# A change to a kernel

A Trainium2 kernel in raw Bass. Each change is traced through the code before it is run; then its result is given, and at the end why.

## The inputs

From the reference program:

~~~python
D_MODEL = 1024
BATCH = 1
SEQ = 256
DEPTH = 1
DEC_BATCH = 8
DEC_SEQ = 1
PAST_LEN = 2048
PAGE_SIZE = 128
CONV_DIM = D_MODEL
CONV_W = 3
HEAD_DIM = 64
N_HEADS = D_MODEL // HEAD_DIM
N_KV = max(N_HEADS // 8, 1)
GROUP = N_HEADS // N_KV
WINDOW = 128
ATTN_BLOCK = 128
ATTN_SCALE = HEAD_DIM ** -0.5
N_BUCKETS = 32
MAX_DISTANCE = 128
NEG_INF = -1e30
N_EXPERTS = 32
TOP_K = 4
D_EXPERT = D_MODEL
SWIGLU_ALPHA = 1.702
SWIGLU_LIMIT = 7.0
MOE_BLOCK = 128
EPS = 1e-5
IN_SPLITS = (CONV_DIM, CONV_DIM, CONV_DIM, N_HEADS * HEAD_DIM, N_KV * HEAD_DIM, N_KV * HEAD_DIM, D_MODEL, D_MODEL)
IN_DIM = sum(IN_SPLITS)
kernel_name = 'hybrid_shortconv_swa_moe_step'
_drawn_inputs = setup_inputs
def setup_inputs(seed: int = 0) -> dict:
    key = jax.random.key(seed)
    ks = jax.random.split(key, 24)
    def nrm(k, shape, s):
        return jax.random.normal(k, shape, jnp.float32) * s
    win_buf = min(WINDOW, PAST_LEN)
    return {
        'x_prompt': nrm(ks[0], (BATCH, SEQ, D_MODEL), 1.0),
        'x_sample': nrm(ks[1], (DEC_BATCH, DEC_SEQ, D_MODEL), 1.0),
        'state_conv': nrm(ks[2], (DEPTH, DEC_BATCH, CONV_W - 1, CONV_DIM), 1.0),
        'cache_k_win': nrm(ks[3], (DEPTH, DEC_BATCH, win_buf, N_KV, HEAD_DIM), 1.0),
        'cache_v_win': nrm(ks[4], (DEPTH, DEC_BATCH, win_buf, N_KV, HEAD_DIM), 1.0),
        'rel_bias': nrm(ks[5], (N_BUCKETS, N_HEADS), 0.5),
        'attn_norm_w': 1.0 + nrm(ks[6], (DEPTH, D_MODEL), 0.01),
        'w_in': nrm(ks[7], (DEPTH, D_MODEL, IN_DIM), D_MODEL ** -0.5),
        'conv_w': nrm(ks[8], (DEPTH, CONV_W, CONV_DIM), CONV_W ** -0.5),
        'q_norm_w': 1.0 + nrm(ks[9], (DEPTH, HEAD_DIM), 0.01),
        'k_norm_w': 1.0 + nrm(ks[10], (DEPTH, HEAD_DIM), 0.01),
        'sinks': nrm(ks[11], (DEPTH, N_HEADS), 0.5),
        'w_out': nrm(ks[12], (DEPTH, D_MODEL, D_MODEL), D_MODEL ** -0.5),
        'ffn_norm_w': 1.0 + nrm(ks[13], (DEPTH, D_MODEL), 0.01),
        'w_router': nrm(ks[14], (DEPTH, D_MODEL, N_EXPERTS), D_MODEL ** -0.5),
        'b_router': nrm(ks[15], (DEPTH, N_EXPERTS), 0.01),
        'w_up': nrm(ks[16], (DEPTH, N_EXPERTS, D_MODEL, 2 * D_EXPERT), D_MODEL ** -0.5),
        'b_up': nrm(ks[17], (DEPTH, N_EXPERTS, 2 * D_EXPERT), 0.01),
        'w_down': nrm(ks[18], (DEPTH, N_EXPERTS, D_EXPERT, D_MODEL), D_EXPERT ** -0.5),
        'b_down': nrm(ks[19], (DEPTH, N_EXPERTS, D_MODEL), 0.01),
    }
def setup_inputs(seed=0):
    import zlib
    import numpy as np
    out = dict(_drawn_inputs(seed))
    spreads = {}
    factors = {'q_norm_w': 8.0,
     'k_norm_w': 4.485,
     'sinks': 41.36,
     'b_up': 8.0,
     'b_down': 8.0,
     'b_router': 2.928}
    for name, (base, spread) in spreads.items():
        noise = np.random.default_rng([zlib.crc32(name.encode()), seed]).standard_normal(out[name].shape)
        drawn = base * np.exp(spread * noise) if base else spread * noise
        out[name] = __import__('jax').numpy.asarray(drawn.astype(out[name].dtype))
    for name, factor in factors.items():
        out[name] = (out[name] * factor).astype(out[name].dtype)
    return out
~~~

## The kernel

This version passes the check below. Parts that the changes do not touch are left out, as marked.

~~~python
from contextlib import ExitStack
import numpy as np
import concourse.bass as bass
from concourse import mybir
from concourse.alu_op_type import AluOpType as ALU
F32 = mybir.dt.float32
BF16 = mybir.dt.bfloat16
I32 = mybir.dt.int32
ACT = mybir.ActivationFunctionType
AX = mybir.AxisListType
D = 1024
SEQ, DEC = 256, 8
NT = SEQ + DEC
KT = D // 128
HD, NKV, GROUP = 64, 2, 8
# ... lines 16 to 19 left out
NE, TOPK = 32, 4
# ... lines 21 to 24 left out
TOK = [(0, 128), (128, 128), (256, DEC)]
CAP = 64
PASSES = -(-NT // CAP)
PAIRS = NE // 2
SLOTS = 6
SLOT = 4096
W_IN_CHUNKS, W_OUT_CHUNKS = 13, 2
FIRST_CHUNKS = W_IN_CHUNKS + W_OUT_CHUNKS
ROWS = 4
# ... lines 34 to 58 left out
def before(c, what="w"):
# ... lines 60 to 64 left out
C_ID, C_IOTA, C_SEL, C_BLK, C_TRI, C_ONE, C_BUCKET, C_N = 0, 128, 193, 227, 355, 483, 611, 739
# ... lines 66 to 83 left out
    tiles = [("k", 0, 0, 0), ("v", 0, 1, 0)]
# ... lines 85 to 127 left out
    after = {n: [] for n in range(len(TILES))}
# ... lines 129 to 133 left out
    for g, at in enumerate(((6, 7, 8, 9), (slot(3, 1), slot(3, 3), slot(3, 5), 14))):
# ... lines 135 to 194 left out
PRE_FILLS = _n
PAIR_FILLS = 10
FIRST_FILLS, LAST_FILLS, REGATHER = 6, 7, 4
PAIR_BASE = PRE_FILLS + FIRST_FILLS - PAIR_FILLS
MAIN_FILLS = PRE_FILLS + FIRST_FILLS + PAIR_FILLS * (PAIRS - 2) + LAST_FILLS
OVER_BASE = MAIN_FILLS + REGATHER - PAIR_FILLS * PAIRS
# ... lines 201 to 208 left out
def counts():
    full = d = a = g = units = 0
# ... lines 211 to 252 left out
    def __init__(self, sem, base=0):
        self.sem, self.n = sem, base
# ... lines 255 to 257 left out
def build(nc, x_prompt, x_sample, state_conv, cache_k, cache_v, rel_bias, attn_norm_w, w_in, conv_w, q_norm_w,
          k_norm_w, sinks, w_out, ffn_norm_w, w_router, b_router, w_up, b_up, w_down, b_down, consts,
          y_prompt, y_sample, conv_prompt, k_prompt, v_prompt, conv_sample, k_sample, v_sample):
    with ExitStack() as ctx:
        def sb(name, shape, dt=F32):
            return ctx.enter_context(nc.sbuf_tensor(name, shape, dt))
        def sem(name):
            return ctx.enter_context(nc.semaphore(name))
# ... lines 266 to 293 left out
        one = Area(0)
# ... lines 295 to 333 left out
        at = [BASE + n * SLOT for n in range(4)]
# ... lines 335 to 339 left out
        two = Area(at[2])
        aT = two.take(512).rearrange("p (r s) -> p r s", r=ROWS)
        y_pair = two.take(D)
# ... lines 343 to 351 left out
        gate_h = [gateT, y_parts.rearrange("p c d -> p (c d)").bitcast(F32)[:, 512:512 + SEQ + 32]]
        assert two.at <= at[3]
        two.at = at[3]
# ... lines 355 to 359 left out
        bias_down = two.take(D // 2).bitcast(BF16)
        sel = two.take(64).bitcast(BF16).rearrange("p (e s) -> p e s", e=2)
# ... lines 362 to 367 left out
        def unit(u):
            if u < SLOTS // 2:
                return ring[:, 2 * u:2 * u + 2, :].rearrange("p a n -> p (a n)")
            return area[:, at[0]:at[0] + 2 * SLOT]
# ... lines 372 to 408 left out
        ident = cst[:, C_ID:C_ID + 128]
        pA = ctx.enter_context(nc.psum_tensor("pA", [128, 2048], F32))
        pB = ctx.enter_context(nc.psum_tensor("pB", [128, 2, 512], F32))
# ... lines 412 to 426 left out
        ring_free = sem("ring_free")
# ... lines 428 to 436 left out
        misc_free = sem("misc_free")
# ... lines 438 to 511 left out
        y_ready = sem("y_ready")
        y_ready_dve = sem("y_ready_dve")
# ... lines 514 to 522 left out
        hn_parts = sem("hn_parts")
        last_piece = {(j, n): sem(f"last_piece{j}_{n}") for j, rows_ in LAST_ROWS.items() for n in range(len(rows_) - 1)}
        y_first = sem("y_first")
        early_free = sem("early_free")
# ... lines 527 to 532 stand in the diff
        stored = sem("stored")
        final_stored = sem("final_stored")
        HALF = NT // 2
        K2 = KT // 2
        t1, r1, w_, c_, s_ = (b.rearrange("p (a n) -> p a n", a=2) for b in (tmp[:, 0, :], tmp[:, 1, :], rt[:], kT, vT))
        bank_x, bank_y = pB[:, 0, 0:NT], pB[:, 1, 0:NT]
        bank_u, bank_v = pA[:, 1024:1024 + NT], pA[:, 1536:1536 + NT]
# ... lines 540 to 561 left out
            n, m = int(name[1]) - 1, int(name[2]) - 1
            t = TILES[2 + 4 * (c - 1)][3] + 2 * n
            return tiles[:, t:t + 2, HALF * m:HALF * m + HALF]
        def first_xs(n):
# ... lines 566 to 571 stand in the diff
            if c == 0:
                dst = ring[:, place(0), 0:2048].rearrange("p (k n) -> p k n", k=KT)
                return [(dst[:, k:k + 4], w[:, k:k + 4, KC_:KC_ + 256]) for k in (0, 4)]
# ... lines 575 to 586 left out
        def _(sp):
            sp.dma_start(x[:, 0, 0:512], x_prompt[0, 0:128, 0:512]).then_inc(x_loaded[0][0], 16)
            sp.dma_start(x[0:DEC, 2, :], x_sample.rearrange("b t d -> (b t) d")).then_inc(x_sample_loaded, 16)
            sp.dma_start(x[:, 0, 512:D], x_prompt[0, 0:128, 512:D]).then_inc(x_loaded[0][1], 16)
            for n, (dst, src) in enumerate(w_in_chunk(0)):
                sp.dma_start(dst, src).then_inc(kv_loaded[n], 16)
            for row, src in ((V_QN, q_norm_w), (V_KN, k_norm_w)):
                sp.dma_start(rows[row:row + 1, :].rearrange("a (h d) -> a h d", h=2),
                             bass.AP(src.tensor, src.offset, [[0, 1], [0, 2], [1, HD]])).then_inc(vecs_loaded, 16)
            sp.dma_start(rb[:], rel_bias).then_inc(rb_loaded, 16)
            for n, (dst, src) in enumerate(w_in_chunk(1)):
# ... lines 598 to 607 left out
            for c in range(2, FIRST_CHUNKS):
                if c in MOVED_BEFORE:
                    move_blocks(MOVED_BEFORE[c])
                if before(c):
                    sp.wait_ge(ring_free, before(c))
# ... lines 613 to 623 left out
            def rows_of(b, i):
                src = up[b // 2, b % 2, bass.ds(i, 1)] if b < UP_CHUNKS else down[b - UP_CHUNKS, bass.ds(i, 1)]
                return src.rearrange("a p n -> (a p) n")
            def whole(b, i, turn):
                u = UNIT[turn % UNITS_KEPT]
                sp.dma_start(unit(u), rows_of(b, i)).then_inc(unit_full[u], 16)
            def half(b, i, turn, h):
                u = UNIT[turn % UNITS_KEPT]
                f = slice(SLOT * h, SLOT * h + SLOT)
                sp.dma_start(unit(u)[:, f], rows_of(b, i)[:, f]).then_inc((unit_half, unit_full)[h][u], 16)
# ... lines 634 to 649 left out
            for j in FIRST_ORDER:
# ... lines 651 to 665 left out
                elif j == "8a":
                    sp.wait_ge(norm_sq, 3)
                    sp.wait_ge(stored, 16 * 11)
                    sp.dma_start(hn_flat[:, 0:2 * D], rows_of(4, 0)[:, 0:2 * D]).then_inc(first_loaded[8], 16)
                    continue
                elif j == "refill":
                    for n in range(4):
                        if n % 2:
                            sp.wait_ge(ring_free, HALF_FREED + n // 2)
                        else:
                            sp.wait_ge(first_free, n // 2 + 1)
                        sp.dma_start(unit(0)[:, D * n:D * n + D],
                                     rows_of(4, 0)[:, D * (n + 2):D * (n + 3)]).then_inc(first_loaded[8 + n // 2], 16)
                    sp.wait_ge(first_free, 3)
                    sp.dma_start(unit(0)[:, 4 * D:6 * D], rows_of(4, 0)[:, 6 * D:8 * D]).then_inc(first_loaded[9], 16)
                    sp.wait_ge(ring_free, FREED[1])
                    sp.dma_start(unit(0)[:, 6 * D:8 * D], rows_of(AHEAD // 2, 1)[:, 6 * D:8 * D]).then_inc(first_loaded[AHEAD], 16)
                    continue
                else:
                    sp.wait_ge(ring_free, max(c for what, c in RING if place(c, what) == FIRST_PLACE[j]) + 1)
                f = slice(SLOT * (j % 2), SLOT * (j % 2) + SLOT)
                sp.dma_start(first_place(j), rows_of(j // 2, 0)[:, f]).then_inc(first_loaded[j], 16)
            for b in range(PAIR_CHUNKS):
                for h in range(2):
                    if 2 * b + h == AHEAD:
                        sp.wait_ge(ring_free, FREED[9])
                        sp.dma_start(unit(0)[:, 4 * D:6 * D], rows_of(b, 1)[:, 4 * D:6 * D]).then_inc(unit_full[0], 16)
                        continue
                    if b < UNITS_KEPT:
                        sp.wait_ge(ring_free, FREED[2 + 2 * b + h if b < 3 else 9])
                    else:
                        j = 2 * (b - UNITS_KEPT) + h
                        if j in EARLY:
                            early(b, 1, b, h, j, PAIR1_FREED + j + 1)
                            continue
                        sp.wait_ge(ring_free, PAIR1_FREED + j + 1)
                    half(b, 1, b, h)
            for b in range(PAIR_CHUNKS):
                turn = PAIR_CHUNKS + b
                freed = turn - UNITS_KEPT
                for h in range(2):
                    j = 2 * freed + h
                    if j in EARLY:
                        early(b, 2, turn, h, j, PAIR1_FREED + j + 1)
                        continue
                    if freed < PAIR_CHUNKS:
                        sp.wait_ge(ring_free, PAIR1_FREED + j + 1)
                    elif h == 0:
                        sp.wait_ge(chunk_free, freed - PAIR_CHUNKS + 1)
                    else:
                        sp.wait_ge(ring_free, LOOP_FREED + freed + 1)
                    half(b, 2, turn, h)
            with sp.Fori(1, PAIRS // 2 - 1) as h:
                pair(h, 1, h * 2 + 1)
                pair(h + 1, 0, h * 2 + 2)
            for b in range(PAIR_CHUNKS):
                turn = 2 * PAIR_CHUNKS * (PAIRS // 2 - 1) + ODD + b
                sp.wait_ge(ring_free, LOOP_FREED + turn - UNITS_KEPT + 1)
                u = UNIT[turn % UNITS_KEPT]
                for h in range(2):
                    j = 2 * b + h
                    if j not in LAST_ROWS:
                        half(b, PAIRS - 1, turn, h)
                        continue
                    r = 0
# ... lines 731 to 736 stand in the diff
                for k, (m, h) in enumerate(OUTPUTS):
                    f = slice(512 * h, 512 * h + 512)
                    sp.wait_ge(misc_free, fills + k + 1)
                    sp.dma_start(y_prompt[0, 128 * m:128 * m + 128, f], x[:, m, f]).then_inc(final_stored, 16)
                sp.wait_ge(misc_free, fills + len(OUTPUTS) + 1)
                for q in range(4):
# ... lines 743 to 755 stand in the diff
                sp.dma_start(y_sample.rearrange("b t d -> (b t) d")[:, f],
# ... lines 757 to 770 stand in the diff
            for q in range(4):
                pool.dma_start(state_rows[32 * q:32 * q + 2 * DEC].rearrange("p (t r) -> p t r", r=32),
                               state_conv.rearrange("b j (t q r) -> q (b j) t r", q=4, r=32)[q]).then_inc(state_loaded, 16)
# ... lines 774 to 782 left out
            pool.dma_start(fnorm[:].rearrange("p (q r) -> p q r", r=ROWS),
                           ffn_norm_w.rearrange("(q p r) -> p q r", p=128, r=ROWS)).then_inc(fnorm_loaded, 16)
# ... lines 785 to 814 left out
            for last, new, out, out_s in ((v_last, v_new, v_prompt, v_sample), (k_last, k_new, k_prompt, k_sample)):
                to = out[0, 0].rearrange("(a s) h d -> s a (h d)", a=4)
                to_s = out_s[0, :, WIN - 1].rearrange("b h d -> b (h d)")
                for q in range(4):
                    f = slice(32 * q, 32 * q + 32)
                    pool.dma_start(to[:, :, f], last[f].rearrange("p (a r) -> p a r", a=4)).then_inc(kv_stored, 16)
# ... lines 821 to 852 left out
            for c in range(3):
                rows_ = slice(32 * c, 32 * c + 32)
# ... lines 855 to 860 left out
        def _(act):
# ... lines 862 to 873 left out
            def raw_columns(h):
                act.wait_ge(x_halves, 2 * h + 2)
                for k in range(4):
                    o = 1024 + 512 * h + 128 * k
                    ins = nc.scalar.activation(xw[:, 4 * h + k, 128:256], pA[:, o:o + 128], ACT.Copy,
# ... lines 879 to 892 left out
            for what, a in STEPS:
# ... lines 894 to 969 left out
                elif what == "norm":
                    width = WIDTH[UNITS[a][0]]
                    act.wait_ge(inverse_ready, a + 1)
                    for h in range(8):
                        ins = nc.scalar.activation(prob[:, h, 0:width], prob[:, h, 0:width], ACT.Copy, scale=stat[:, 40 + h:41 + h])
# ... lines 975 to 983 left out
                elif what == "s_exp":
                    act.wait_ge(sexp_in, 1)
                    for r in range(4):
                        row = s_prob[:, r // 2, r % 2]
# ... lines 988 to 990 left out
            for what, a in BRANCH:
                if what == "out":
# ... lines 993 to 999 left out
                    for h in ((0, 1) if a == 2 else (half,)):
# ... lines 1001 to 1003 left out
                        ins = nc.scalar.activation(hn[0:r, 2 if a else 0, f], x[0:r, a, f], ACT.Square,
                                                   accum_out=stat[0:r, 2 * a + h:2 * a + h + 1])
                    if h == 1:
                        ins.then_inc(norm_sq, 1)
                elif what == "half":
# ... lines 1009 to 1011 left out
                    ins = nc.scalar.activation(hn[:, 2, f], x[:, 1, f], ACT.Square, accum_out=stat[:, 3 + a:4 + a])
                    if a == 1:
                        ins.then_inc(norm_sq, 1)
# ... lines 1015 to 1028 left out
            for n in (1, 3):
                act.wait_ge(first_full, n + 1)
                f = slice(256 * n, 256 * n + 256)
                nc.scalar.activation(xrow[:, f], first_xs(n), ACT.Copy).then_inc(first_rows_act, 1)
            def hn_split(n):
# ... lines 1034 to 1037 left out
                nc.scalar.activation(hn_two[:, 0], src, ACT.Copy).then_inc(hn_high, 1)
                act.wait_ge(hn_rest, n + 1)
                nc.scalar.activation(hn_two[:, 1], src, ACT.Copy).then_inc(hn_mid, 1)
                act.wait_ge(hn_low_ready, n + 1)
                nc.scalar.activation(src.bitcast(BF16), hn_two.rearrange("p c d -> p (c d)"), ACT.Copy).then_inc(hn_parts, 1)
            def pair(g, kind):
                turned = (early_aT if kind == "first" else aT).rearrange("p r s -> p (r s)")
                for e in range(2):
# ... lines 1046 to 1053 left out
                    if e == 0:
# ... lines 1055 to 1058 left out
                        nc.scalar.activation(turned, pA[:, 0:512], ACT.Copy).then_inc(aT_ready, 1)
                act.wait_ge(aT_full, 2 * g + 2)
                if kind == "whole":
                    turned = last_aT.rearrange("p r s -> p (r s)")
                nc.scalar.activation(turned, pA[:, 1024:1536], ACT.Copy).then_inc(aT_ready, 1)
                if kind == "first":
                    act.wait_ge(rms_ready, 3)
                    for m in range(2):
# ... lines 1067 to 1078 stand in the diff
                        act.dma_start(y_sample.rearrange("b t d -> (b t) d")[:, f],
                                      sample_out[32 * q:32 * q + DEC, :]).then_inc(final_stored, 16)
                    return
                act.wait_ge(down_done, 2 * g + (2 if kind == "first" else 1))
                nc.scalar.activation(y_pair[0:64, 0:512], pB[0:64, 0, :], ACT.Copy)
                nc.scalar.activation(y_pair[0:64, 512:1024], pB[64:128, 0, :], ACT.Copy)
                act.wait_ge(down_done, 2 * g + 2)
                nc.scalar.activation(y_pair[64:128, 0:512], pB[0:64, 1, :], ACT.Copy).then_inc(y_ready, 1)
# ... lines 1087 to 1089 left out
                act.wait_ge(y_ready, g + 1)
                for h in range(2):
                    f = slice(512 * h, 512 * h + 512)
                    if h:
                        act.wait_ge(y_ready_dve, g + 1)
                    nc.scalar.activation(y_parts[:, 0, f], y_pair[:, f], ACT.Copy, scale=gate_col).then_inc(y_high, 1)
                for h in range(2):
                    f = slice(512 * h, 512 * h + 512)
                    act.wait_ge(y_rest, 2 * g + (h + 1))
                    nc.scalar.activation(y_parts[:, 1, f], y_pair[:, f], ACT.Copy).then_inc(y_mid, 1)
            pair(0, "first")
            pair(1, "second")
            with act.Fori(2, PAIRS - 1) as i:
                pair(i, "steady")
            pair(PAIRS - 1, "whole")
            act.wait_ge(flag_ready, 1)
            over = act.value_load(flag[0:1, 0:1], min_val=0, max_val=1)
            with act.If(over > 0):
                with act.Fori(1, PASSES) as q:
                    with act.Fori(0, PAIRS) as i:
                        pair(q * PAIRS + i, "over")
        @block.vector
        def _(dve):
            V = nc.vector
            step = Count(dve_step)
            def link(ins):
                ins.then_inc(dve_step, 1)
# ... lines 1117 to 1226 left out
            for what, a in STEPS:
# ... lines 1228 to 1240 left out
                elif what == "s_cols":
# ... lines 1242 to 1245 left out
                    ins = squared(1)
# ... lines 1247 to 1361 left out
                elif what == "bias":
# ... lines 1363 to 1371 left out
                    for kv in range(NKV):
                        ins = V.scalar_tensor_tensor(
# ... lines 1374 to 1394 left out
                elif what == "turn" and a < len(UNITS):
# ... lines 1396 to 1398 left out
                    ins = V.transpose(probT[:, 0].rearrange("p h q -> p (h q)"), stage[0])
# ... lines 1400 to 1423 left out
                elif what == "s_norm":
# ... lines 1425 to 1427 left out
                    rows_ = s_prob.rearrange("p kv m s -> p (kv m) s")
# ... lines 1429 to 1432 left out
                elif what == "s_values":
                    b = misc_bank()
                    for kv in range(NKV):
                        src = b[HD * kv:HD * kv + HD, 0:64].rearrange("p (n j o) -> p o j n", j=4, o=2)
                        for odd in range(2):
                            ins = V.tensor_copy(ya[HD * odd:HD * odd + HD, 4 * kv:4 * kv + 4, SEQ:], src[:, odd])
# ... lines 1439 to 1448 left out
            for k in range(KT):
                ins = V.tensor_scalar(w_router_sb[:, k, :], w_router_sb[:, k, :],
# ... lines 1451 to 1459 left out
            def first_picks(m):
                for e in range(2):
                    ins = V.tensor_scalar(gathers[m][:, CAP * e:CAP * e + CAP], cst[:, C_IOTA + 1:C_IOTA + 1 + CAP], t32[:, m, e:e + 1],
# ... lines 1463 to 1465 left out
            for what, a in BRANCH:
                if what == "out":
                    a, half = a
                    r = TOK[a][1]
                    for h in ((0, 1) if a == 2 else (half,)):
# ... lines 1471 to 1480 left out
                        for j in range(4):
                            ins = V.tensor_tensor(xs, pB[32 * j:32 * j + DEC, h, :], xs, ALU.add)
# ... lines 1483 to 1522 left out
                elif what == "count":
# ... lines 1524 to 1530 left out
                    if a == 0:
                        first_picks(0)
                        for j in range(3):
                            ins = V.tensor_scalar(s_pos[32 * j:32 * j + DEC, 0:NE], t32[0:DEC, 2, :], -1.0, None, ALU.add)
                        link(ins)
                        s_picks(s_pos[0:96, 0:2]).then_inc(s_pick_ready, 1)
                elif what == "logits":
                    r = TOK[a][1]
                    rows_ = slice(0, r)
# ... lines 1540 to 1584 left out
            for n, a in enumerate((2, 0, 1)):
                rows_ = slice(0, TOK[a][1])
# ... lines 1587 to 1601 left out
            def pair(g, i, kind):
                base = {"first": PRE_FILLS, "over": OVER_BASE + PAIR_FILLS * g}.get(kind, PAIR_BASE + PAIR_FILLS * g)
# ... lines 1604 to 1632 left out
                def add(k, m, h):
                    xo = x[:, m, 512 * h:512 * h + 512]
                    V.tensor_tensor(xo, bank(k), xo, ALU.add).then_inc(misc_free, 1)
                def add_sample(k):
                    V.tensor_tensor(sample_out, bank(k)[:, 0:256], sample_out, ALU.add).then_inc(misc_free, 1)
                def gate_rows(k):
# ... lines 1639 to 1646 left out
                    V.tensor_copy(gate_h[1][64:128, 0:NT], b[0:64, 0:NT]).then_inc(misc_free, 1)
# ... lines 1648 to 1653 left out
                def y_last():
                    dve.wait_ge(down_done, 2 * g + 2)
                    V.tensor_copy(y_pair[64:128, 512:1024], pB[64:128, 1, :]).then_inc(y_ready_dve, 1)
                def y_split():
                    for h in range(2):
                        f = slice(512 * h, 512 * h + 512)
                        dve.wait_ge(y_high, 2 * g + (h + 1))
                        V.scalar_tensor_tensor(out=y_pair[:, f], in0=y_pair[:, f], scalar=gate_col, in1=y_parts[:, 0, f],
                                               op0=ALU.mult, op1=ALU.subtract).then_inc(y_rest, 1)
                    for h in range(2):
                        f = slice(512 * h, 512 * h + 512)
                        dve.wait_ge(y_mid, 2 * g + (h + 1))
                        V.tensor_tensor(y_parts[:, 2, f], y_pair[:, f], y_parts[:, 1, f], ALU.subtract).then_inc(y_low, 1)
# ... lines 1667 to 1673 left out
                if kind in ("steady", "second", "last"):
                    dve.wait_ge(misc_free, base)
# ... lines 1676 to 1687 left out
                    if kind != "last":
# ... lines 1689 to 1695 left out
                        x_turned(1, bank(9)).then_inc(misc_free, 1)
                        y_split()
                    else:
# ... lines 1699 to 1711 stand in the diff
                    V.tensor_reduce(stat[:, 60:61], bank(0)[:, 0:NE], AX.X, ALU.max).then_inc(misc_free, 1)
                    dve.wait_ge(misc_free, base + 1)
                    V.tensor_scalar(flag_f32[:], stat[0:1, 60:61], float(CAP), None, ALU.is_gt).then_inc(total_over, 1)
# ... lines 1715 to 1718 left out
                    for m in range(2):
                        ins = V.tensor_scalar(gathers[m].rearrange("p (e s) -> p e s", e=2), pick[:, m], stat[:, 12 + m:13 + m], None, ALU.mult)
                    ins.then_inc(first_pick, 1)
# ... lines 1722 to 1734 left out
                else:
                    dve.wait_ge(misc_free, base)
# ... lines 1737 to 1752 left out
            with dve.Fori(2, PAIRS - 1) as i:
                pair(i, i, "steady")
            pair(PAIRS - 1, PAIRS - 1, "last")
# ... lines 1756 to 1762 stand in the diff
                with dve.Fori(1, PASSES) as q:
                    with dve.Fori(0, PAIRS) as i:
                        pair(q * PAIRS + i, i, "over")
        @block.tensor
        def _(pe):
# ... lines 1768 to 1772 left out
            def matmul(out, w, m, start=True, stop=True):
                return pe.matmul(out, w, m, start=start, stop=stop, skip_group_check=True)
            def tr(out, src):
                return pe.transpose(out, src, ident[0:src.shape[0], 0:src.shape[0]])
# ... lines 1777 to 1782 left out
            def keep_busy(w, m, n):
                for _ in range(n):
                    matmul(pB[:, 0, 0:m.shape[1]], w, m)
            def product(c, s):
# ... lines 1787 to 1794 left out
                last = 2 + 4 * (c - 1) - 1
                if s == 0:
                    pe.wait_ge(ring_full[place(c)], filled(c))
                    if opening:
                        pe.wait_ge(tile_free_dve, DVE_TILES[last - 1] + 1)
# ... lines 1800 to 1803 left out
                elif s == 1:
# ... lines 1805 to 1809 left out
                    if opening:
                        pe.wait_ge(tile_free_dve, DVE_TILES[last] + 1)
# ... lines 1812 to 2165 left out
            def pair(g, pairs2, odd, kind, halves=False, pair1=False, pair2=False, left_over=None):
                first, last = kind == "first", kind == "last"
                base = {"first": PRE_FILLS, "over": OVER_BASE + PAIR_FILLS * g}.get(kind, PAIR_BASE + PAIR_FILLS * g)
# ... lines 2169 to 2172 left out
                def loaded(j, whole=False):
                    b, h = j // 2, j % 2
                    if first:
                        pe.wait_ge(first_loaded[j], 16 * (FIRST_PIECES[j] - (j == AHEAD)))
                        return first_place(j)
                    turn = (ODD if odd else EVEN) + b
                    u = UNIT[turn % UNITS_KEPT]
                    if pair1 and j == AHEAD:
                        pe.wait_ge(first_loaded[AHEAD], 16 * FIRST_PIECES[AHEAD])
                    early_j = PAIR_CHUNKS * 2 * (g - 1) + j - 2 * UNITS_KEPT if halves else -1
                    if early_j in EARLY:
                        pe.wait_ge(first_loaded[early_j], 16 * (FIRST_PIECES[early_j] + EARLY[early_j] - 1))
                    if last and j in LAST_ROWS and not whole:
                        pe.wait_ge(last_piece[j, 0], 16)
                    elif (last or halves) and h == 0:
                        n = 1 + len(HALF_PAIRS) * PAIR_CHUNKS // UNITS_KEPT if last else 1
                        at_ = turn if last else PAIR_CHUNKS * (g - 1) + b
                        pe.wait_ge(unit_half[u], 16 * (n + at_ // UNITS_KEPT))
                    elif last or halves or h == 0:
                        pe.wait_ge(unit_full[u], 16 * PAIRS2_TURNS * pairs2 + 16 * (turn // UNITS_KEPT + 1))
                    return unit(u)[:, SLOT * h:SLOT * h + SLOT]
                def frees(j):
                    return j in FIRST_PLACE if first else pair1 or j % 2 == 1
                def up(j, freed=False):
# ... lines 2197 to 2203 left out
                    elif j in (0, 2):
                        pe.wait_ge(misc_free, base - 1 + j // 2 - (1 if pair1 else 0))
                    w = loaded(j)
                    for k in (2 * c, 2 * c + 1):
                        if last and j in LAST_ROWS and k % 2:
                            loaded(j, whole=True)
                        row = w[:, 2048 * (k % 2):2048 * (k % 2) + 2048]
                        for n in range(2):
                            for a in range(2):
                                mm = matmul(up_out(e, a, n), xsT[:, k, 64 * e:64 * e + 64], columns_of(row, a, n),
                                            start=(k == 0 and not (first and e == 0)), stop=(k == KT - 1))
                                if freed and k == 2 * c and n == a == 0:
                                    mm.then_inc(ring_free, 1)
# ... lines 2217 to 2222 left out
                        if first and j == k == 0:
                            mm.then_inc(ring_free, 1)
# ... lines 2225 to 2228 left out
                    elif frees(j):
                        mm.then_inc(ring_free, 1)
                    elif pair2 and j in (0, 2):
                        mm.then_inc(chunk_free, 1)
                def y_rows(e, a):
                    c = 64 * (a ^ (last and e))
                    return slice(c, c + 64)
                def biases(e):
                    if e == 0:
                        pe.wait_ge(sel_ready, g + 1)
                    if not first:
# ... lines 2240 to 2248 stand in the diff
                        o = 1024 * e + 128 * r
                        mm = tr(pA[:, o:o + 128], (early_lin if first else lin[:, e, :])[:, r:512:ROWS])
                        if freed and r == 0:
                            mm.then_inc(ring_free, 1)
                    mm.then_inc(aT_full, 1)
                def down(e, h, freed=False, between=None):
                    if h == 0:
                        pe.wait_ge(aT_ready, 2 * g + (e + 1))
                    j = 2 * UP_CHUNKS + 2 * e + h
# ... lines 2258 to 2271 stand in the diff
                                mm.then_inc(ring_free, 1)
                        if pair1 and j in EARLY and r == ROWS // 2 - 1:
                            mm.then_inc(early_free, 1)
                    if h == 1:
                        mm.then_inc(down_done, 1)
                    elif frees(j):
                        mm.then_inc(ring_free, 1)
                def gate_turn(b, freed=False):
                    pe.wait_ge(gpick_ready, g + 1)
                    for m, (t0, r) in enumerate(TOK):
                        mm = tr(b[:, t0:t0 + r], gpick[0:r, m].rearrange("p e s -> p (e s)"))
                        if freed and m == 0:
                            mm.then_inc(ring_free, 1)
# ... lines 2285 to 2294 left out
                def scatter_sample(b, freed=False, parts=True):
                    for c in range(3 if parts else 1):
                        for q in range(4):
                            f = slice(256 * q, 256 * q + 256)
                            if parts:
                                mm = matmul(b[32 * q:32 * q + 32, 0:256], pickT[:, SEQ:], y_parts[:, c, f],
                                            start=(c == 0), stop=(c == 2))
                            else:
                                mm = matmul(b[32 * q:32 * q + 32, 0:256], gateT[:, SEQ:], y_pair[:, f])
                            if freed and c == q == 0:
                                mm.then_inc(ring_free, 1)
                    mm.then_inc(misc_full, 1)
                def own_scatters(k):
                    for n, (m, h) in enumerate(OUTPUTS):
                        b = bank(k + n)
                        if m == 0:
# ... lines 2311 to 2340 stand in the diff
                    pe.wait_ge(s_pick_ready, g + 2)
                if kind in ("steady", "last"):
                    up(0)
# ... lines 2344 to 2366 left out
                    up(5)
                    if not pair1:
                        act_turn(0)
# ... lines 2370 to 2375 stand in the diff
                            pe.wait_ge(hn_parts, 2)
                        gather(bank(5), 0)
                    up(7)
                    if not last:
                        if pair1:
                            pe.wait_ge(hn_parts, 4)
                        gather(bank(6), 1, freed=True)
                    gate_turn(bank(5 if last else 7), freed=last)
# ... lines 2384 to 2390 stand in the diff
                        act_turn(1, freed=True)
                        x_turn(bank(8), 0)
                    down(1, 0, freed=last, between=first_expert_sums if last else None)
                    down(1, 1)
                    if not last:
# ... lines 2396 to 2491 left out
~~~

## The check

Each version is built for the chip and then run in the instruction-level simulator with its race detector on. The run must end, and the outputs must be finite and agree with the reference within bounds. A version can fail by a data race, a semaphore race, a deadlock, NaN or inf, wrong values, a read of memory that it has not written, or a refusal by the build. The simulator fills memory that was never written with NaN and refuses most reads of bytes that still belong to an earlier tile. The race detector takes semaphore waits and drains, with what follows from them, as order. Queue order serves between TensorE's matmuls and transposes, except in the row-tile case below; on another engine it does not order a compute instruction's write after an earlier compute instruction's read, whatever the distance. It also counts as data races, when nothing orders them, two engines on one PSUM bank and 32-partition quadrant, reads included; two matmuls from different row tiles of one tiling mode into one bank and quadrant; and two Pool instructions in which different Q7 cores both read or both write the same 16 partitions, the cores being counted from each operand's start partition. A wait on an engine's compute instruction covers its earlier compute instructions. Most reads of SBUF or PSUM bytes last written under another tensor's name are refused, padding included.

## Change 1, to the kernel above

~~~diff
--- before.py
+++ after.py
@@ -527,6 +527,10 @@
         chunk_free = sem("chunk_free")
         first_free = sem("first_free")
         sample_cleared = sem("sample_cleared")
+        last_half = sem("last_half")
+        half_done = sem("half_done")
+        half_act = sem("half_act")
+        half_dve = sem("half_dve")
         last_full = sem("last_full")
         last_dve = sem("last_dve")
         last_act = sem("last_act")
@@ -566,6 +570,17 @@
             return pB[:, n, 0:256] if n < 2 else pA[:, 512 * n:512 * n + 256]
         def half_out(n):
             return pB[:, 0, 0:256] if n else pA[:, 1536:1792]
+        def last_down(a, h):
+            rows_ = slice(64 - 64 * a, 128 - 64 * a)
+            return pA[rows_, 512:768] if h else pB[rows_, 1, 0:256]
+        def last_sums(m, a):
+            if m:
+                return pA[:, 1024 + 512 * a:1536 + 512 * a]
+            return pB[:, 0, :] if a else pA[:, 0:512]
+        def quarters_of(row, a):
+            return row.rearrange("p (h a c) -> p h a c", h=2, a=2)[:, :, a]
+        def in_two(row):
+            return row.rearrange("p (h c) -> p h c", h=2)
         block = ctx.enter_context(nc.Block())
         def w_in_chunk(c):
             w = w_in.rearrange("(k p) n -> p k n", p=128)
@@ -731,6 +746,11 @@
                     for n, size in enumerate(LAST_ROWS[j]):
                         f = slice(SLOT * h + D * r, SLOT * h + D * (r + size))
                         r += size
+                        if j == 11 and r == ROWS:
+                            cut = SLOT * h + D * (ROWS - 1) + 512
+                            first_half = slice(cut - 512, cut)
+                            sp.dma_start(unit(u)[:, first_half], rows_of(b, PAIRS - 1)[:, first_half]).then_inc(last_half, 16)
+                            f = slice(cut, cut + 512)
                         signal = (unit_half, unit_full)[h][u] if r == ROWS else last_piece[j, n]
                         sp.dma_start(unit(u)[:, f], rows_of(b, PAIRS - 1)[:, f]).then_inc(signal, 16)
             def store(fills):
@@ -743,13 +763,10 @@
                     f = slice(256 * q, 256 * q + 256)
                     sp.dma_start(y_sample.rearrange("b t d -> (b t) d")[:, f],
                                  sample_out[32 * q:32 * q + DEC, :]).then_inc(final_stored, 16)
-            sp.wait_ge(last_dve, 1)
-            sp.wait_ge(last_act, 1)
-            sp.dma_start(y_prompt[0, 128:256, :], x[:, 1, :]).then_inc(final_stored, 16)
-            for h in range(2):
-                f = slice(512 * h, 512 * h + 512)
-                sp.wait_ge(last_dve, 2 + h)
-                sp.dma_start(y_prompt[0, 0:128, f], x[:, 0, f]).then_inc(final_stored, 16)
+            for n, m in enumerate((1, 0)):
+                sp.wait_ge(last_dve, n + 1)
+                sp.wait_ge(last_act, n + 1)
+                sp.dma_start(y_prompt[0, 128 * m:128 * m + 128, :], x[:, m, :]).then_inc(final_stored, 16)
             sp.wait_ge(misc_free, MAIN_FILLS)
             for q in (2, 3):
                 f = slice(256 * q, 256 * q + 256)
@@ -757,14 +774,14 @@
                              sample_out[32 * q:32 * q + DEC, :]).then_inc(final_stored, 16)
             sp.wait_ge(flag_ready, 1)
             over = sp.value_load(flag[0:1, 0:1], min_val=0, max_val=1)
-            sp.wait_ge(final_stored, 16 * 7)
+            sp.wait_ge(final_stored, 16 * 6)
             with sp.If(over > 0):
                 with sp.Fori(1, PASSES) as q:
                     with sp.Fori(0, PAIRS // 2) as h:
                         pair(q * (PAIRS // 2) + h, 0, h * 2)
                         pair(q * (PAIRS // 2) + h, 1, h * 2 + 1)
                 store(OVER_BASE + PAIR_FILLS * PAIRS * PASSES - 5)
-                sp.wait_ge(final_stored, 16 * 15)
+                sp.wait_ge(final_stored, 16 * 14)
         @block.gpsimd
         def _(pool):
             pool.wait_ge(cleared, 1)
@@ -1067,12 +1084,17 @@
                         nc.scalar.activation(hn[:, m, :], x[:, m, :], ACT.Copy, scale=stat[:, 12 + m:13 + m]).then_inc(hn_ready, 1)
                 if kind == "whole":
                     act.wait_ge(down_done, 2 * g + 1)
-                    nc.scalar.activation(y_pair[0:64, 0:512], pB[0:64, 0, :], ACT.Copy)
-                    nc.scalar.activation(y_pair[64:128, 512:1024], pB[64:128, 0, :], ACT.Copy).then_inc(y_first, 1)
+                    for a in range(2):
+                        rows_ = slice(64 * a, 64 * a + 64)
+                        ins = nc.scalar.activation(quarters_of(y_pair[rows_], a), in_two(pB[rows_, 0, :]), ACT.Copy)
+                    ins.then_inc(y_first, 1)
+                    act.wait_ge(half_done, 1)
+                    nc.scalar.activation(y_pair[64:128, 0:256], last_down(0, 0), ACT.Copy).then_inc(half_act, 1)
                     act.wait_ge(down_done, 2 * g + 2)
-                    nc.scalar.activation(y_pair[64:128, 0:512], pB[64:128, 1, :], ACT.Copy).then_inc(y_ready, 1)
-                    act.wait_ge(last_full, 2)
-                    nc.scalar.activation(x[:, 1, 512:1024], pA[:, 1536:2048], ACT.Copy).then_inc(last_act, 1)
+                    nc.scalar.activation(y_pair[64:128, 512:768], last_down(0, 1), ACT.Copy).then_inc(y_ready, 1)
+                    for n, (m, a) in enumerate(((1, 1), (0, 0))):
+                        act.wait_ge(last_full, 2 + n)
+                        nc.scalar.activation(quarters_of(x[:, m, :], a), in_two(last_sums(m, a)), ACT.Copy).then_inc(last_act, 1)
                     act.wait_ge(misc_free, MAIN_FILLS)
                     for q in range(2):
                         f = slice(256 * q, 256 * q + 256)
@@ -1699,13 +1721,14 @@
                         activate(1)
                         select(0)
                         gate_rows(5)
+                        dve.wait_ge(half_done, 1)
+                        V.tensor_copy(y_pair[0:64, 256:512], last_down(1, 0)).then_inc(half_dve, 1)
                         dve.wait_ge(down_done, 2 * g + 2)
-                        V.tensor_copy(y_pair[0:64, 512:1024], pB[0:64, 1, :]).then_inc(y_ready_dve, 1)
-                        for full, (m, h) in ((1, (1, 0)), (3, (0, 0)), (4, (0, 1))):
+                        V.tensor_copy(y_pair[0:64, 768:1024], last_down(1, 1)).then_inc(y_ready_dve, 1)
+                        for full, (m, a) in ((1, (1, 0)), (4, (0, 1))):
                             dve.wait_ge(last_full, full)
-                            xo = x[:, m, 512 * h:512 * h + 512]
-                            c = 1024 * m + 512 * h
-                            V.tensor_tensor(xo, pA[:, c:c + 512], xo, ALU.add).then_inc(last_dve, 1)
+                            xo = quarters_of(x[:, m, :], a)
+                            V.tensor_tensor(xo, in_two(last_sums(m, a)), xo, ALU.add).then_inc(last_dve, 1)
                         add_sample(6)
                 elif kind == "first":
                     activate(0)
@@ -1756,7 +1779,7 @@
             dve.wait_ge(flag_ready, 1)
             over = dve.value_load(flag[0:1, 0:1], min_val=0, max_val=1)
             with dve.If(over > 0):
-                dve.wait_ge(final_stored, 16 * 7)
+                dve.wait_ge(final_stored, 16 * 6)
                 for k in range(REGATHER):
                     dve.wait_ge(misc_full, MAIN_FILLS + k + 1)
                     (gathered, x_turned)[k // 2](k % 2, pM[:, (MAIN_FILLS + k) % 2, :]).then_inc(misc_free, 1)
@@ -2240,9 +2263,20 @@
                         pe.wait_ge((y_ready, y_ready_dve)[e], g)
                     if not (first and e == 0):
                         up_biases(e)
+                    if last and e == 1:
+                        last_bias(0)
+                        return
                     for a in range(2):
+                        if last:
+                            matmul(in_two(pB[y_rows(e, a), e, :]), sel[0:96, e, :],
+                                   quarters_of(bias_down[0:96], a), stop=False)
+                            continue
                         matmul(pB[y_rows(e, a), e, :], sel[0:96, e, :], bias_down[0:96, 512 * a:512 * a + 512],
                                stop=False)
+                def last_bias(h):
+                    for a in range(2):
+                        f = slice(512 * h + 256 * a, 512 * h + 256 * a + 256)
+                        matmul(last_down(a, h), sel[0:96, 1, :], bias_down[0:96, f], stop=False)
                 def act_turn(e, freed=False):
                     pe.wait_ge(a_ready, 2 * g + (e + 1))
                     for r in range(ROWS):
@@ -2258,14 +2292,38 @@
                     w = loaded(j)
                     rows_T = early_aT if first else last_aT if last and e == 1 else aT
                     for r in range(ROWS):
-                        if between and r == 2:
-                            between()
+                        if between and r >= 2:
+                            between(r)
+                        if last and (j, r) == (11, ROWS - 1):
+                            for n in range(2):
+                                if n == 0:
+                                    pe.wait_ge(last_half, 16)
+                                else:
+                                    loaded(j, whole=True)
+                                for a in range(2):
+                                    f = slice(D * r + 512 * n + 256 * a, D * r + 512 * n + 256 * a + 256)
+                                    mm = matmul(last_down(a, n), rows_T[:, r, 64 * h:64 * h + 64], w[:, f], start=False)
+                                if n == 0:
+                                    mm.then_inc(half_done, 1)
+                            continue
                         if last and j in LAST_ROWS and r == ROWS - LAST_ROWS[j][-1]:
                             loaded(j, whole=True)
                         elif last and j == 11 and r == 2:
                             pe.wait_ge(last_piece[11, 1], 16)
                         for a in range(2):
                             w_r = first_down(j, r) if first else w[:, D * r:D * r + D]
+                            if last and e == 1:
+                                for n in range(2):
+                                    mm = matmul(last_down(a, n), rows_T[:, r, 64 * h:64 * h + 64],
+                                                w_r[:, 512 * n + 256 * a:512 * n + 256 * a + 256], start=False, stop=False)
+                                    if freed and r == a == n == 0:
+                                        mm.then_inc(ring_free, 1)
+                                continue
+                            if last:
+                                mm = matmul(in_two(pB[y_rows(e, a), e, :]),
+                                            rows_T[:, r, 64 * h:64 * h + 64], quarters_of(w_r, a),
+                                            start=False, stop=(h == 1 and r == ROWS - 1))
+                                continue
                             mm = matmul(pB[y_rows(e, a), e, :], rows_T[:, r, 64 * h:64 * h + 64], w_r[:, 512 * a:512 * a + 512],
                                         start=False, stop=(h == 1 and r == ROWS - 1))
                             if freed and r == a == 0:
@@ -2311,30 +2369,34 @@
                             pe.wait_ge((y_ready, y_ready_dve)[h], g + 1)
                         t0, r = TOK[m]
                         matmul(b[0:r, :], gateT[:, t0:t0 + r], y_pair[:, 512 * h:512 * h + 512]).then_inc(misc_full, 1)
-                def last_residual():
-                    matmul(pA[:, 1536:2048], ident, x[:, 1, 512:1024], stop=False)
-                def first_expert_sums():
-                    pe.wait_ge(misc_free, base + 6)
-                    pe.wait_ge(y_first, 1)
-                    for h in range(2):
-                        s = slice(64 * h, 64 * h + 64)
-                        c = 1024 + 512 * h
-                        matmul(pA[:, c:c + 512], gate_h[h][s, 128:256], y_pair[s, 512 * h:512 * h + 512],
-                               start=(h == 0), stop=False)
+                def last_residual(m, a):
+                    matmul(in_two(last_sums(m, a)), ident, quarters_of(x[:, m, :], a), stop=False)
+                def expert_sum(e, m, a, h):
+                    s = slice(64 * (a ^ e), 64 * (a ^ e) + 64)
+                    f = slice(512 * h + 256 * a, 512 * h + 256 * a + 256)
+                    return matmul(last_sums(m, a)[:, 256 * h:256 * h + 256], gate_h[a][s, 128 * m:128 * m + 128],
+                                  y_pair[s, f], start=False, stop=(e == 1))
+                def first_expert_sums(r):
+                    m = ROWS - 1 - r
+                    if m == 1:
+                        pe.wait_ge(misc_free, base + 6)
+                        pe.wait_ge(y_first, 1)
+                    for a in range(2):
+                        s = slice(64 * a, 64 * a + 64)
+                        matmul(in_two(last_sums(m, a)), gate_h[a][s, 128 * m:128 * m + 128], quarters_of(y_pair[s], a),
+                               start=(m != a), stop=False)
                 def last_scatter():
                     b = bank(6)
-                    pe.wait_ge(y_ready, g + 1)
-                    pe.wait_ge(y_ready_dve, g + 1)
                     for h in range(2):
-                        s = slice(64 - 64 * h, 128 - 64 * h)
-                        c = 1024 + 512 * h
-                        matmul(pA[:, c:c + 512], gate_h[h][s, 128:256], y_pair[s, 512 * h:512 * h + 512],
-                               start=False).then_inc(last_full, 1)
-                    for h in range(2):
-                        matmul(pA[:, 512 * h:512 * h + 512], gate_h[h][:, 0:128],
-                               y_pair[:, 512 * h:512 * h + 512]).then_inc(last_full, 1)
+                        pe.wait_ge((half_act, y_ready)[h], 1 + g * h)
+                        pe.wait_ge((half_dve, y_ready_dve)[h], 1 + g * h)
+                        for m in (1, 0):
+                            for a in range(2):
+                                mm = expert_sum(1, m, a, h)
+                                if h:
+                                    mm.then_inc(last_full, 1)
                     for q in range(4):
-                        mm = matmul(b[32 * q:32 * q + 32, 0:256], gate_h[q // 2][:, SEQ:], y_pair[:, 256 * q:256 * q + 256])
+                        mm = matmul(b[32 * q:32 * q + 32, 0:256], gate_h[q % 2][:, SEQ:], y_pair[:, 256 * q:256 * q + 256])
                     mm.then_inc(misc_full, 1)
                 def next_gather_ready():
                     pe.wait_ge(pick_ready, g + 2)
@@ -2370,6 +2432,8 @@
                     up(6)
                     if pair1:
                         act_turn(0)
+                    if last:
+                        last_bias(1)
                     if not last:
                         next_gather_ready()
                         if pair1:
@@ -2384,7 +2448,8 @@
                     down(0, 0)
                     if last:
                         act_turn(1)
-                        last_residual()
+                        last_residual(0, 0)
+                        last_residual(1, 1)
                         down(0, 1)
                     else:
                         down(0, 1)
~~~

### Trace

1. Hunks in order, no judgement.
- Semaphores `last_half`, `half_done`, `half_act`, `half_dve` are added.
- Helpers are added: `last_down(a, h)` (pB bank 1 columns 0:256, or pA 512:768), `last_sums(m, a)` (pA banks 0, 2, 3 and pB bank 0), `quarters_of`, `in_two`.
- The last weight piece, j = 11, becomes two DMAs.
- SP's final prompt stores go from three to two; the `final_stored` totals become 6 and 14.
- ACT "whole": y_pair copies are laid out by quarters, there is a half-time copy, and two sums are copied into x.
- DVE "last": a half-time copy and two adds; its `final_stored` wait is 6.
- PE: `biases`, `last_bias`, `down`, `last_residual`, `first_expert_sums`, `last_scatter`, and the places where they are called.

2. Helper geometry. `quarters_of(row, a)` on 1024 columns gives columns 512h+256a+c, shape [p,2,256]; `in_two` on 512 columns gives [p,2,256]. Every pairing in the diff (matmul out with moving operand, activation out with in, `tensor_tensor`) has this shape. Outputs are 512 fp32, one bank at most. The DVE add has one PSUM input and one SBUF input. The operands are legal.

3. The weight DMA. For j = 11, `cut = SLOT*h + 3072 + 512`; the first half is row 3 columns 0:512 on `last_half`, and `f` is the other 512 on `unit_full`. Does the last piece hold just one row? `LAST_ROWS` is left out, but `r == 2` waits `last_piece[11, 1]` while piece 0 is waited at entry, so pieces of 2, 1, 1 rows fit. PE's n = 0 reads D*3+256a, inside the first half, after `wait_ge(last_half, 16)`; n = 1 reads the rest after `loaded(j, whole=True)`, which for h = 1 takes the `unit_full` branch with an unchanged count. Each DMA has its own semaphore, so the skill's warning on two DMAs in flight sharing one does not apply.

4. `down` for the last pair. e = 0: `in_two(pB[y_rows(0,a),0,:])` with `quarters_of(w_r, a)`; rows 64a hold quarters a. The `continue` skips the `freed` increment, but down(0,0) and down(0,1) pass no `freed`. e = 1, j = 10: `freed` is kept at r = a = n = 0, one increment. j = 11, r = 3: the n = 0, a = 1 matmul increments `half_done`, and `mm` is then the n = 1, a = 1 matmul, which takes `down_done`. Counts agree.

5. `last_bias(1)` writes pA 512:768 with start on, after `up(6)`. Could expert 0's activation still be reading bank 1? `act_turn(0)` runs after `up(5)` for this pair and waits `a_ready` at 2g+1. Its outputs at `1024 * e` suggest expert 0 owns banks 0 and 1; `up_out` and the activation lines are left out. Expert 0's biases must precede that activation, so `sel_ready` has been waited. `last_bias(0)` into pB bank 1 follows `pe.wait_ge((y_ready, y_ready_dve)[e], g)`, with e = 0 waited earlier; both readers of pair 14 are done. Its start clears bits for both row halves of the bank in turn, disjoint quadrants.

6. Residuals. `last_residual(0, 0)` overwrites bank 0, where `act_turn(0)`'s transposes stood. ACT read them before `aT_ready` 2g+1, which down(0,0) has already waited. `last_residual(1, 1)` writes bank 3 after `act_turn(1)` waited `a_ready` 2g+2. Is x[:,0,:] final? Pair 14's four adds are the early misc fills. Rows 1, half 1 were read at the same point before the change, and gate fill 5 comes just before. The bodies of `bank` and `OUTPUTS` are left out; own_scatters waits on y_ready only at m = 0, so within each half the m = 0 output comes first, and both are covered by an order good for (1,1).

7. `first_expert_sums`. `between(r)` runs at r = 2 (m = 1) and r = 3 (m = 0). m = 1 waits `base + 6` and `y_first`; m = 0 comes later in the same queue. Starts: (1,0) and (0,1) start; (1,1) and (0,0) accumulate on the residual. (1,0) overwrites bank 2, whose transposes ACT had read by `aT_ready` 2g+2, waited in down(1,0). (0,1) overwrites pB bank 0 after ACT's two reads, the second carrying `y_first`. The open groups of `last_down` are in pB bank 1 and pA bank 1, so no start clears them.

8. Row tiles. Expert 0 uses K rows 64a and expert 1 rows 64(a^1), into the same `last_sums` bank: different row tiles of one mode, which the PSUM page of the Trainium skill says software must order. Is there a wait? PE's h = 0 sums wait `half_act` and `half_dve`; both producers waited `half_done`, from a down(1,1) matmul issued after all four first sums. A wait on it covers them. h = 1 uses the same row tile as h = 0, in program order.

9. Half-time reads. ACT reads pB[64:128,1], DVE reads pB[0:64,1]: different quadrants. Meanwhile PE writes pA bank 1 and later banks 0, 2, 3 and pB 0. After `down_done`, ACT and DVE read different halves of pA bank 1, while PE's h = 0 sums touch other banks. The bank conflict does not arise.

10. y_pair contents. Expert 1's a = 0 goes to rows 64:128, columns 0:256 and 512:768 (ACT); a = 1 to rows 0:64, columns 256:512 and 768:1024 (DVE). Expert 0 filled the complementary quarters, so neither overwrites what the first sums read. `gate_h[a]` has expert 0 at rows 64a and expert 1 at the other half, as `gate_h[1][64:128] <- b[0:64]` shows. Sample: quarter q has a = q % 2, hence `gate_h[q % 2]`. Correct.

11. `last_full`: (1,0)=1, (1,1)=2, (0,0)=3, (0,1)=4. DVE waits 1 and 4, ACT 2 and 3. The copied sums are exactly those with a residual, and the added ones lack it; each x quarter gets its residual once. ACT's write of x follows PE's residual read through `last_full`. Concurrent readers and writers are in different banks.

12. Stores. m = 1 waits dve 1 and act 1; m = 0 waits 2 and 2. Two prompt plus four sample stores make 6; eight more make 14. SP and DVE both use 6. Is there a cycle? PE waits `y_first`, which needs only down(0,1); ACT and DVE wait `half_done`, which comes after that on PE; DVE's `gate_rows(5)` comes first. None.

13. Weighing. No fault was found in the printed lines. The riskiest access is `last_bias(1)` into pA bank 1 while expert 1 is still loading, closed by `pe.wait_ge(a_ready, 2 * g + (e + 1))` in `act_turn(0)`; next is the row-tile reuse, closed by `half_done` through `half_act` and `half_dve`. Residual risk sits in the omitted `bank`, `up_out` and activation lines. The forecast is that the version passes.

Verdict before the run: it passes the check (chance of passing: 83 in 100).

### Result

The version passed the check. It also gave the right result on a Trainium2 chip.

## Why change 1 passed

A near version failed with a data race:

~~~text
PsumBankConflict: PSUM bank conflict (core 0): PE WRITE(pA) and the earlier PE WRITE(pA) both use PSUM bank 2, partitions 0-31, and nothing orders them: the earlier instruction is PE instruction #3580 and engine PE is only synchronized with PE instructions through #3571. PSUM collision: two Tensor Engine matmuls from different row tiles (stationary operands at SBUF partitions 0 and 64, tiling mode 64x128) write the same PSUM bank quadrant (partitions 0-127 and 0-127) without ordering. The PE array runs different row tiles of one tiling mode concurrently; on trn2 this is NRT error 1004 (PSUM_COLLISION) at 4 or more fp32 columns per matmul and silently wrong sums at 1-2 columns.
[cut]
~~~

From that version to this one (the hunks that bear on the fault; 9 others are left out):

~~~diff
--- before.py
+++ after.py
@@ -574,8 +574,12 @@
             rows_ = slice(64 - 64 * a, 128 - 64 * a)
             return pA[rows_, 512:768] if h else pB[rows_, 1, 0:256]
-        def last_sums(m, h):
+        def last_sums(m, a):
             if m:
-                return pA[:, 1024 + 512 * h:1536 + 512 * h]
-            return pB[:, 0, :] if h else pA[:, 0:512]
+                return pA[:, 1024 + 512 * a:1536 + 512 * a]
+            return pB[:, 0, :] if a else pA[:, 0:512]
+        def quarters_of(row, a):
+            return row.rearrange("p (h a c) -> p h a c", h=2, a=2)[:, :, a]
+        def in_two(row):
+            return row.rearrange("p (h c) -> p h c", h=2)
         block = ctx.enter_context(nc.Block())
         def w_in_chunk(c):
@@ -2373,10 +2370,11 @@
                         t0, r = TOK[m]
                         matmul(b[0:r, :], gateT[:, t0:t0 + r], y_pair[:, 512 * h:512 * h + 512]).then_inc(misc_full, 1)
-                def last_residual(m, h):
-                    matmul(last_sums(m, h), ident, x[:, m, 512 * h:512 * h + 512], stop=False)
-                def expert_sum(e, m, h, a, start=False):
+                def last_residual(m, a):
+                    matmul(in_two(last_sums(m, a)), ident, quarters_of(x[:, m, :], a), stop=False)
+                def expert_sum(e, m, a, h):
                     s = slice(64 * (a ^ e), 64 * (a ^ e) + 64)
-                    return matmul(last_sums(m, h)[:, 256 * a:256 * a + 256], gate_h[a][s, 128 * m:128 * m + 128],
-                                  y_pair[s, 512 * h + 256 * a:512 * h + 256 * a + 256], start=start, stop=(e == 1))
+                    f = slice(512 * h + 256 * a, 512 * h + 256 * a + 256)
+                    return matmul(last_sums(m, a)[:, 256 * h:256 * h + 256], gate_h[a][s, 128 * m:128 * m + 128],
+                                  y_pair[s, f], start=False, stop=(e == 1))
                 def first_expert_sums(r):
                     m = ROWS - 1 - r
@@ -2384,9 +2382,8 @@
                         pe.wait_ge(misc_free, base + 6)
                         pe.wait_ge(y_first, 1)
-                    own = 1 - m
-                    expert_sum(0, m, own, 0, start=True)
-                    expert_sum(0, m, 1 - own, 1)
-                    expert_sum(0, m, own, 1)
-                    expert_sum(0, m, 1 - own, 0)
+                    for a in range(2):
+                        s = slice(64 * a, 64 * a + 64)
+                        matmul(in_two(last_sums(m, a)), gate_h[a][s, 128 * m:128 * m + 128], quarters_of(y_pair[s], a),
+                               start=(m != a), stop=False)
                 def last_scatter():
                     b = bank(6)
@@ -2394,8 +2391,9 @@
                         pe.wait_ge((half_act, y_ready)[h], 1 + g * h)
                         pe.wait_ge((half_dve, y_ready_dve)[h], 1 + g * h)
-                        expert_sum(1, 1, h, 0)
-                        expert_sum(1, 0, h, 1)
-                        expert_sum(1, 1, h, 1).then_inc(last_full, 1)
-                        expert_sum(1, 0, h, 0).then_inc(last_full, 1)
+                        for m in (1, 0):
+                            for a in range(2):
+                                mm = expert_sum(1, m, a, h)
+                                if h:
+                                    mm.then_inc(last_full, 1)
                     for q in range(4):
                         mm = matmul(b[32 * q:32 * q + 32, 0:256], gate_h[q % 2][:, SEQ:], y_pair[:, 256 * q:256 * q + 256])
~~~

The easiest place to break was the pair of row tiles in the final sums. `gate_h[a]` holds expert 0 at partitions `64 * a` and expert 1 in the other half, so each sum contracts over 64 partitions at 0 or 64. The rule is on the PSUM page and in the message: matmuls from different row tiles of one tiling mode must not write one bank and quadrant unordered.

The near version indexed `last_sums` by output half. Bank 2 was its (1, 0), and `expert_sum(0, m, own, 0, start=True)` and `expert_sum(0, m, own, 1)` used partitions 0 and 64 there, with only queue order between them. That is likely the reported pair; the expert 1 calls mixed tiles in a bank the same way.

Here `return pA[:, 1024 + 512 * a:1536 + 512 * a]` and `return pB[:, 0, :] if a else pA[:, 0:512]` give each a its own bank, so one expert uses one row tile per bank. The tile flips only between experts. `pe.wait_ge((half_act, y_ready)[h], 1 + g * h)` and its DVE twin order that flip: both producers waited for `half_done`, set by a matmul after all four first sums. The kernel before the change likewise kept one tile per expert in each of its two split banks, 2 and 3, flipping only after `y_ready` and `y_ready_dve`.

The trace in hindsight. The forecast was right. No step that the verdict rests on is false. Step 2 is too broad where it gives every pairing in the diff the shape [p,2,256] and 512 outputs: the `last_down` matmuls and copies and the `expert_sum` matmuls work on plain runs of 256 columns, which match as well. Step 8 decided it: expert 0 uses rows 64a, expert 1 rows 64(a^1), and the wait chain through `half_done` separates them. It leaves implicit that banks indexed by a keep one expert to one tile, which is exactly what the near version lacked.

Step 3 inferred pieces of 2, 1, 1 rows without `LAST_ROWS`. Step 5 leaned on `up_out`, which is left out. Step 6 inferred the order of the earlier x adds from partly hidden `own_scatters`, `bank` and `OUTPUTS`. The simulator pass settles those doubts for the checker; the separate chip run gave the right result.

To carry over. When a change splits matmul contractions into 64-partition halves, list for each PSUM bank and quadrant the stationary start partition of every writer of one tiling mode, and require a semaphore chain or an explicit drain, not queue order, wherever it changes.
